# A change to a kernel

A Trainium2 kernel in raw Bass. Each change is traced through the code before it is run; then its result is given, and at the end why.

## The inputs

From the reference program:

~~~python
D_MODEL = 1024
BATCH = 1
SEQ = 1024
DEPTH = 1
DEC_BATCH = 8
DEC_SEQ = 1
PAST_LEN = 1024
PAGE_SIZE = 128
MIX_WIDTH = D_MODEL
HEAD_DIM = 64
CONV_A_WIDTH = MIX_WIDTH // 4
CONV_A_KERNEL = 31
H_DELTA = (3 * MIX_WIDTH) // (8 * HEAD_DIM)
H_FOX = (3 * MIX_WIDTH) // (8 * HEAD_DIM)
DELTA_WIDTH = H_DELTA * HEAD_DIM
FOX_WIDTH = H_FOX * HEAD_DIM
SHORT_CONV = 4
DELTA_CHUNK = 64
Q_BLOCK = 128
FORGET_BIAS_INIT = 2.0
D_FF = ((-(-8 * D_MODEL // 3) + 255) // 256) * 256
SPLITS = [
    CONV_A_WIDTH,
    2 * CONV_A_WIDTH,
    2 * CONV_A_WIDTH + 3 * DELTA_WIDTH,
    2 * CONV_A_WIDTH + 4 * DELTA_WIDTH,
    2 * CONV_A_WIDTH + 4 * DELTA_WIDTH + H_DELTA,
    2 * CONV_A_WIDTH + 4 * DELTA_WIDTH + 2 * H_DELTA,
    2 * CONV_A_WIDTH + 4 * DELTA_WIDTH + 2 * H_DELTA + 3 * FOX_WIDTH,
]
N_IN = SPLITS[-1] + H_FOX
kernel_name = 'hymba_conformer_gdn_fox_step'
~~~

The reference program's inputs, by name, type and shape:

~~~text
x_prompt: float32 [1, 1024, 1024]
x_sample: float32 [8, 1, 1024]
cache_k: float32 [1, 80, 128, 6, 64]
cache_v: float32 [1, 80, 128, 6, 64]
cache_logf: float32 [1, 80, 128, 6]
page_table: int32 [8, 8]
state_conv_a: float32 [1, 8, 30, 256]
state_conv_b: float32 [1, 8, 3, 1152]
state_delta: float32 [1, 8, 6, 64, 64]
w_in: float32 [1, 1024, 3218]
conv_a_w: float32 [1, 31, 256]
conv_a_b: float32 [1, 256]
ln_a_g: float32 [1, 256]
ln_a_b: float32 [1, 256]
conv_b_w: float32 [1, 4, 1152]
a_log: float32 [1, 6]
dt_bias: float32 [1, 6]
norm_b_g: float32 [1, 64]
f_bias: float32 [1, 6]
w_out: float32 [1, 1024, 1024]
g_pre_mix: float32 [1, 1024]
g_post_mix: float32 [1, 1024]
g_pre_ffn: float32 [1, 1024]
g_post_ffn: float32 [1, 1024]
w_gate: float32 [1, 1024, 2816]
w_up: float32 [1, 1024, 2816]
w_down: float32 [1, 2816, 1024]
~~~

## The kernel

This version passes the check below. Parts that the changes do not touch are left out, as marked.

~~~python
from contextlib import ExitStack
import concourse.bass as bass
import numpy as np
from concourse import mybir
F32 = mybir.dt.float32
F32R = mybir.dt.float32r
I32 = mybir.dt.int32
ALU = mybir.AluOpType
ACT = mybir.ActivationFunctionType
AX_X = mybir.AxisListType.X
P = 128
D = 1024
SEQ = 1024
NS = 8
T = SEQ + NS
KD = D // P
NG = 3
TG = T // NG
NT = 12
TT = T // NT
HD = 64
H = 6
PAIRS = H // 2
DW = H * HD
# ... lines 25 to 29 left out
NC = SEQ // P
PAGE = 128
NPAGE = 8
# ... lines 33 to 37 left out
NV = DW + 3 * H
# ... lines 39 to 41 left out
T_A, T_GATE, T_QB, T_KB, T_VB, T_Z, T_QC, T_KC = 0, 2, 4, 7, 10, 13, 16, 19
NEG = -1e30
SCALE = HD ** -0.5
RMS_EPS = 1e-6
# ... lines 46 to 52 left out
O_VTOK = O_CONST + 16640
O_PROJ = O_VTOK + 9 * NV * 4 + 24
O_H = O_PROJ + NPROJ * T * 4
O_W = O_H + 2 * KD * T * 4
# ... lines 57 to 65 stand in the diff
    def __init__(self, nc):
        super().__init__()
# ... lines 68 to 73 left out
def semaphores(nc, ctx, *names):
    got = [nc.alloc_semaphore(n) for n in names]
    ctx.own.extend(got)
    return got
def constants(nc, m):
    off = O_CONST
    def put(name, shape, dt=F32):
        nonlocal off
        t = nc.alloc_sbuf_tensor_at(name, shape, dt, offset=off)
        n = 4
        for s in shape[1:]:
            n *= s
        off += (n + 31) // 32 * 32
        return t
    m.ident = put("ident", [P, P])
    m.cumul = put("cumul", [P, P])
    m.later = put("later", [P, P])
    m.ones = put("ones", [P, P])
    m.head_ones = put("head_ones", [P, P])
# ... lines 93 to 96 left out
    m.head_rows = put("head_rows", [2 * H, H, P])
# ... lines 98 to 100 left out
    m.state = put("state", [P, PAIRS, HD])
    m.eps = put("eps", [P, 4])
    m.gates = put("gates", [P, NC + 1, 3 * H])
    m.pages = put("pages", [1, NS * NPAGE], I32)
    assert off <= O_VTOK, off
def fox_sample_tensors(nc, m):
    at = nc.alloc_sbuf_tensor_at
    m.fs_logf = at("fs_logf", [P, NS, NPAGE, H], F32, offset=O_FOX)
    m.fs_s = at("fs_s", [P, NS, NPAGE, H], F32, offset=O_FOX + NS * NPAGE * H * 4)
# ... lines 110 to 119 stand in the diff
        eng.dma_start(to[:, g], cache[0, bass.ds(page, 1)].rearrange("a t h d -> (a t) (h d)")).then_inc(signal, 16)
def load_and_transpose(nc, m):
    with Phase(nc) as ctx:
        sb = lambda n, s, o, dt=F32: nc.alloc_sbuf_tensor_at(n, s, dt, offset=o)
        m.xT = sb("xT", [P, KD, T], O_PROJ)
# ... lines 125 to 127 left out
        ps = ctx.enter_context(nc.psum_tensor("ps_xT", [P, 2, KD, P], F32))
        ps_cols = ctx.enter_context(nc.psum_tensor("ps_cols", [P, 512], F32))
        const_in, params_in, cols_done, x_turned, x_copied_even, x_spilled = semaphores(
            nc, ctx, "const_in", "params_in", "cols_done", "x_turned", "x_copied_even", "x_spilled")
        x_in = semaphores(nc, ctx, *[f"x_in{n}" for n in range(4)])
        cols_turned, x_copied_odd = semaphores(nc, ctx, "cols_turned", "x_copied_odd")
        x_copied = (x_copied_even, x_copied_odd)
        tiles = NC + 1
        with nc.Block() as block:
            @block.sync
            def _(sp):
                sp.dma_start(m.ident[:], m.tables[0]).then_inc(const_in, 16)
# ... lines 140 to 192 left out
            def _(dve):
                for n in range(0, tiles, 2):
                    w = P if n < NC else NS
                    dve.wait_ge(x_turned, n + 1)
                    dve.tensor_copy(m.xT[:, :, n * P:n * P + w], ps[:, 0, :, 0:w]).then_inc(x_copied_even, 1)
                for c, v in enumerate((RMS_EPS, LN_EPS, 1.0)):
                    dve.memset(m.eps[:, c:c + 1], v).then_inc(cols_done, 1)
                dve.wait_ge(cols_turned, 1)
                dve.tensor_copy(m.cols_a[:], ps_cols[:, 0:N_COLS_A]).then_inc(cols_done, 1)
                dve.tensor_copy(m.cols_b[:], ps_cols[:, P:P + N_COLS_B]).then_inc(cols_done, 1)
class Chain:
    def __init__(self, eng, sem):
        self.eng, self.sem, self.n = eng, sem, 0
    def __call__(self, instruction):
        instruction.then_inc(self.sem, 1)
        self.n += 1
        self.eng.wait_ge(self.sem, self.n)
# ... lines 210 to 222 left out
        last = pe.matmul(ps[:, g, t:t + TT], inv[:, c:c + 1].to_broadcast([TT, P]), m.ident[0:TT, 0:TT], start=True, stop=True)
    return last
def rms_norm(nc, m, tag, src, g, hi, lo, tmp_at):
    with Phase(nc) as ctx:
        sq = nc.alloc_sbuf_tensor_at(f"{tag}_sq", [P, 2, T], F32, offset=tmp_at)
        small = nc.alloc_sbuf_tensor_at(f"{tag}_small", [TT, 3, NT], F32, offset=tmp_at + 2 * T * 4)
        ps_sum = ctx.enter_context(nc.psum_tensor(f"{tag}_ps_sum", [TT, 512], F32))
        ps = ctx.enter_context(nc.psum_tensor(f"{tag}_ps", [P, NG, 512], F32))
        squared, summed, with_eps, rooted, inverted, spread, scaled, hi_done, lo_done, chain = semaphores(
            nc, ctx, *[f"{tag}_{n}" for n in ("squared", "summed", "with_eps", "rooted", "inverted", "spread",
                                              "scaled", "hi_done", "lo_done", "chain")])
        with nc.Block() as block:
            @block.scalar
            def _(act):
                for k in range(KD):
                    if k >= 2:
                        act.wait_ge(summed, k - 1)
                    act.activation(sq[:, k % 2], src[:, k], ACT.Square).then_inc(squared, 1)
                root(act, small, with_eps).then_inc(rooted, 1)
                for k in range(KD):
                    act.wait_ge(scaled, k + 1)
                    act.copy(hi[:, k], sq[:, k % 2]).then_inc(hi_done, 1)
            @block.tensor
            def _(pe):
                for k in range(KD):
                    pe.wait_ge(squared, k + 1)
                    for c in range(NT):
                        last = pe.matmul(ps_sum[:, c:c + 1], sq[:, k % 2, c * TT:(c + 1) * TT], m.ones[:, 0:1],
                                         start=(k == 0 and c == 0), stop=(k == KD - 1), skip_group_check=True)
                    last.then_inc(summed, 1)
                pe.wait_ge(inverted, 1)
                spread_tokens(pe, m, ps, small[:, 1]).then_inc(spread, 1)
            @block.vector
            def _(dve):
                step = Chain(dve, chain)
# ... lines 258 to 277 left out
        at = nc.alloc_sbuf_tensor_at
# ... lines 279 to 284 left out
        ps = [ctx.enter_context(nc.psum_tensor(f"{tag}_ps{s}", [P, NG, 512], F32)) for s in range(2)]
# ... lines 286 to 291 left out
            def _(sp):
                for (col, tiles), t0 in zip(spans, firsts):
                    with sp.Fori(0, tiles // 2) as i:
                        for s in range(2):
                            sp.wait_ge(w_lo_2_ahead, i * 2 + (t0 + s + 1))
                            sp.dma_start(ring.raw[s][:], w.rearrange("(k p) n -> p k n", p=P)[
                                :, :, bass.ds(i * (2 * P) + (col + s * P), P)]).then_inc(w_in[s], 16)
            @block.scalar
            def _(act):
                for (col, tiles), t0 in zip(spans, firsts):
                    with act.Fori(0, tiles // 2) as i:
                        for s in range(2):
                            act.wait_ge(w_in[s], i * 16 + (t0 // 2 + 1) * 16)
                            act.wait_ge(multiplied_2_ahead, i * 2 + (t0 + s + 1))
                            act.copy(ring.hi[s][:], ring.raw[s][:]).then_inc(w_hi, 1)
# ... lines 307 to 338 left out
        at = nc.alloc_sbuf_tensor_at
# ... lines 340 to 342 left out
        ps = ctx.enter_context(nc.psum_tensor("ps_rows", [P, 4, 512], F32))
# ... lines 344 to 349 left out
            def _(pool):
                pool.memset(m.vtok[:, NC], 0.0).then_inc(cleared, 1)
            @block.sync
            def _(sp):
                for k in range(KD):
                    sp.dma_start(raw[:, k, 0:DW + H], w[:, k, COL_VC:N_IN]).then_inc(w_in, 16)
                sp.dma_start(raw[:, :, DW + H:NV], w[:, :, COL_BETA:COL_QC]).then_inc(w_in, 16)
            @block.scalar
            def _(act):
                act.wait_ge(w_in, 16 * (KD + 1))
                for k in range(KD):
                    act.copy(w_hi[:, k], raw[:, k]).then_inc(hi_cut, 1)
# ... lines 362 to 385 left out
def convolve(nc, m):
    with Phase(nc) as ctx:
        at = nc.alloc_sbuf_tensor_at
        off = O_H + KD * T * 4
# ... lines 390 to 404 left out
        small = at("cv_small", [TT, 3, NT * 2 * H], F32, offset=off + 19456)
# ... lines 406 to 426 left out
        with nc.Block() as block:
# ... lines 428 to 567 left out
            def _(pool):
                pool.memset(pad[:, :, 0:KA - 1], 0.0).then_inc(zeroed, 1)
                for b in range(NS):
                    for g in range(NPAGE):
                        page = pool.value_load(m.pages[0:1, b * NPAGE + g:b * NPAGE + g + 1], min_val=0,
                                               max_val=NPHYS - 1)
                        pool.dma_start(m.fs_logf[:, b, g], m.cache_logf[0, bass.ds(page, 1)].rearrange(
                            "a t h -> (a t) h")).then_inc(m.logf_in, 16)
            @block.vector
            def _(dve):
                step = Chain(dve, chain)
# ... lines 579 to 640 left out
def gates(nc, m):
    with Phase(nc) as ctx:
        off = O_H + KD * T * 4
        at = nc.alloc_sbuf_tensor_at
# ... lines 645 to 651 left out
        args, exps, ones, logs, chain, stored, done = semaphores(
# ... lines 653 to 660 left out
        turned, rows_done, own_done, own_spread, later_summed, biased = semaphores(
            nc, ctx, *["gt_" + t for t in ("turned", "rows_done", "own_done", "own_spread", "later_summed", "biased")])
        flat = lambda t: t.rearrange("p b g h -> p (b g h)")
        with nc.Block() as block:
            @block.sync
            def _(sp):
                sp.wait_ge(done, 1)
                sp.dma_start(m.o_f_p[0, 0].rearrange("(c p) h -> p c h", p=P), m.gates[:, 0:NC, 0:H]).then_inc(
                    stored, 16)
                sp.dma_start(m.o_f_s[0, :, 0], m.gates[0:NS, NC, 0:H]).then_inc(stored, 16)
                sp.wait_ge(stored, 32)
# ... lines 672 to 706 left out
            def _(dve):
                step = Chain(dve, chain)
# ... lines 709 to 740 left out
def delta_rule(nc, m):
    with Phase(nc) as ctx:
        off = O_H + KD * T * 4
        def put(name, shape):
            nonlocal off
            t = nc.alloc_sbuf_tensor_at("dl_" + name, shape, F32, offset=off)
            n = 4
            for d in shape[1:]:
                n *= d
            off += (n + 31) // 32 * 32
            return t
# ... lines 752 to 763 left out
        k_decayed = put("k_decayed", [P, H, HD])
        q_exp = put("q_exp", [P, PAIRS, P])
        q_decayed = put("q_decayed", [P, PAIRS, P])
# ... lines 767 to 773 stand in the diff
        btt = lambda e, n: three(2 + 2 * e + n)
        bs = lambda e: three(6 + e)
        half = lambda e: slice(e * HD, (e + 1) * HD)
        LEVELS = 6
        names = ("staged_1", "gate_staged", "cum_ready", "exp_ready", "beta_ready", "prod_ready", "diff_done",
                 "decay_done", "q_exp_done", "beta_used", "lower_done", "qk_done", "lower_turned", "t_init", "tt_init",
# ... lines 780 to 782 left out
        (staged, gate_staged, cum_ready, exp_ready, beta_ready, prod_ready, diff_done, decay_done, q_exp_done,
         beta_used, lower_done, qk_done, lower_turned, t_init, tt_init, kv_turned_1, rhs_done, x_done, y_done,
         tt_done, t_done, w_done, neg_w_done, v_done, v_copied, q_decayed_1, o_done, o_copied_2, s_done,
         s_updated_1, chain, s_zero, final_stored, cums_copied, sequence_set, q_spread, q_used, scored) = semaphores(nc, ctx, *["dl_" + n for n in names])
# ... lines 787 to 799 stand in the diff
                                 m.state[half(e)]).then_inc(final_stored, 16)
                sp.wait_ge(final_stored, 32)
            @block.scalar
            def _(act):
                act.sem_inc(o_copied_2, 2)
                with act.Fori(0, NC) as c:
                    act.wait_ge(kv_turned_1, c + 1)
                    act.wait_ge(q_decayed_1, c + 1)
                    act.copy(qkv[:], m.proj[:, T_QB:T_QB + 9, bass.ds(c * P, P)]).then_inc(staged, 1)
                    act.wait_ge(cums_copied, c + 1)
                    act.wait_ge(s_updated_1, c + 1)
                    act.activation(exps[:], cums[:], ACT.Exp).then_inc(exp_ready, 1)
                    act.copy(sequence[:], m.ident[0:NS, bass.ds(c, 1)]).then_inc(sequence_set, 1)
                    for e in range(2):
                        act.wait_ge(diff_done, c * 2 + (e + 1))
                        act.activation(q_exp[half(e)], bx(e)[half(e)], ACT.Exp).then_inc(q_exp_done, 1)
                        act.activation(decay[:, e], decay[:, e], ACT.Exp).then_inc(decay_done, 1)
# ... lines 817 to 850 left out
            def _(dve):
# ... lines 852 to 856 left out
                with dve.Fori(0, NC) as c:
# ... lines 858 to 876 left out
                    for e in range(2):
# ... lines 878 to 880 left out
                        dve.tensor_tensor(t_tt[:, e, 0], t_tt[:, e, 0], ident3, ALU.add).then_inc(t_init, 1)
                    for lv in range(LEVELS):
                        for e in range(2):
# ... lines 884 to 886 left out
                            dve.tensor_tensor(y[:, e], y[:, e], ident3, ALU.add).then_inc(y_done, 1)
                        if lv == 0:
# ... lines 889 to 893 left out
                            dve.tensor_tensor(rhs[:, :, 0:HD], rows(7), heads(gb[:, H:2 * H]), ALU.mult).then_inc(
# ... lines 895 to 898 left out
                            dve.tensor_tensor(rhs[:, :, HD:P], rows(6), heads(beta_exp[:]), ALU.mult).then_inc(
# ... lines 900 to 906 stand in the diff
                    dve.tensor_reduce(m.fs_s[:].rearrange("p b g h -> p (b g h)")[:, bass.ds(c * (NPAGE * H), NPAGE * H)],
                                      keys[:].rearrange("p g (h d) -> p (g h) d", h=H), AX_X, ALU.add).then_inc(scored, 1)
                    dve.wait_ge(s_done, c * 2 + 2)
                    for e in range(2):
                        dve.tensor_tensor(m.state[half(e)], m.state[half(e)],
# ... lines 912 to 914 left out
                    dve.tensor_tensor(m.state[half(0)], m.state[half(0)], btt(0, 0)[half(0), :, 0:HD], ALU.add).then_inc(
                        s_zero, 1)
                    dve.tensor_tensor(m.state[half(1)], m.state[half(1)], btt(1, 0)[half(1), :, 0:HD], ALU.add).then_inc(
# ... lines 918 to 921 left out
            def _(pe):
                pe.sem_inc(kv_turned_1, 1)
                with pe.Fori(0, NC) as c:
# ... lines 925 to 994 left out
                    for e in range(2):
# ... lines 996 to 1000 left out
                        last.then_inc(o_done, 1)
                    pe.wait_ge(q_used, c + 1)
                    for e in range(2):
                        for i in range(3):
                            last = pe.matmul(btt(e, 0)[half(e), i, 0:HD], k_decayed[:, 2 * i + e], v_new[:, e, i],
                                             start=True, stop=True)
                        last.then_inc(s_done, 1)
def samples(nc, m):
# ... lines 1009 to 1023 stand in the diff
            n = 4
            for d in shape[1:]:
                n *= d
# ... lines 1027 to 1087 stand in the diff
                pe.wait_ge(decay_done, 2)
                for b in range(NS):
                    last = pe.matmul(ps[:, 6, b * 2 * H:(b + 1) * 2 * H], m.ident[0:NS, b:b + 1].to_broadcast([NS, P]),
                                     ab[:], start=True, stop=True)
# ... lines 1092 to 1135 stand in the diff
                    last = pe.transpose(ps[0:H, g, t:t + TT], small[:, 1, c * H:(c + 1) * H], m.ident[0:TT, 0:TT])
# ... lines 1137 to 1150 stand in the diff
                act.activation(ab[:, 0:H], m.gates[0:NS, NC, H:2 * H], ACT.Exp).then_inc(decay_done, 1)
                act.wait_ge(turned, 1)
# ... lines 1153 to 1175 stand in the diff
                                             ALU.max)
                fox_step(last)
                dve.tensor_tensor(peak[:], peak[:], own_all[:], ALU.max).then_inc(peaked, 1)
                dve.wait_ge(peak_turned, 1)
# ... lines 1180 to 1222 stand in the diff
                    dve.wait_ge(spread, i + 1)
# ... lines 1224 to 1238 stand in the diff
        def put(name, shape):
            nonlocal off
            t = nc.alloc_sbuf_tensor_at("fx_" + name, shape, F32, offset=off)
            n = 4
            for d in shape[1:]:
                n *= d
            off += (n + 31) // 32 * 32
            return t
        before = put("before", [P, NC, H])
        neg_c = put("neg_c", [P, H, NC])
        neg_c2 = put("neg_c2", [P, 2, NC])
        q = put("q", [P, SEQ])
        k = put("k", [P, SEQ])
        v = put("v", [P, NC, P])
# ... lines 1253 to 1262 stand in the diff
        (summed_before, cum_done, neg_c_done, staged, pair_done_1, bias_spread, bias_done, s_done, shifted, maxed,
         exp_done, turned, copied_dve, copied_act, pv_done, inv_done, o_scaled, o_turned, y_done, waited,
         mask_done) = semaphores(
             nc, ctx, *["fx_" + n for n in (
# ... lines 1267 to 1272 stand in the diff
        groups, of_unit = [], []
        for u, (e, i) in enumerate(units):
            mine = [(u, b, min(b + 4, i + 1)) for b in range(0, i + 1, 4)]
            of_unit.append(range(len(groups), len(groups) + len(mine)))
# ... lines 1277 to 1283 stand in the diff
                with pool.Fori(0, PAIRS) as j:
                    pool.wait_ge(pair_done_1, j + 1)
                    one = lambda t: t.rearrange("p a t -> p (a t)")
                    pool.tensor_copy(q[:], one(m.proj[:, bass.ds(j + T_QC, 1), 0:SEQ])).then_inc(staged, 1)
                    pool.tensor_copy(k[:], one(m.proj[:, bass.ds(j + T_KC, 1), 0:SEQ])).then_inc(staged, 1)
                    pool.tensor_copy(v[:], m.vtok[:, 0:NC, bass.ds(j * P, P)]).then_inc(staged, 1)
                    pool.tensor_copy(neg_c2[:], neg_c[:, bass.ds(j * 2, 2)]).then_inc(staged, 1)
            @block.tensor
            def _(pe):
# ... lines 1293 to 1295 left out
                pe.matmul(ps_t[0][:, 0:NC * H], m.ones[:], before[:], start=False, stop=True).then_inc(cum_done, 1)
# ... lines 1297 to 1318 left out
                def values(j, u):
                    e, i = units[u]
                    for n in of_unit[u]:
                        pe.wait_ge((copied_dve, copied_act)[n % 2], j * (G // 2) + (n // 2 + 2))
                    for b in range(i + 1):
                        last = pe.matmul(ps_o[e][:, i], pt[u % 2][:, b], v[:, b, half(e)], start=(b == 0), stop=(b == i))
                    last.then_inc(pv_done, 1)
                with pe.Fori(0, PAIRS) as j:
# ... lines 1327 to 1339 left out
                    values(j, U - 1)
                    pe.wait_ge(o_scaled, j * 2 + 2)
                    for b in range(NC):
                        last = pe.transpose(ps_s[b // 4][:, b % 4 * P:(b % 4 + 1) * P], o[:, b], m.ident[:])
                        if b % 4 == 3:
# ... lines 1345 to 1350 stand in the diff
                act.wait_ge(cum_done, 1)
                act.mul(neg_c[:], ps_t[0][:, 0:NC * H].rearrange("p (t h) -> p h t", h=H), -1.0 / SCALE).then_inc(
                    neg_c_done, 1)
                with act.Fori(0, PAIRS) as j:
                    for e in range(2):
                        act.wait_ge(bias_spread, j * 2 + (e + 1))
                        act.copy(bias[e][:], ps_s[e][:]).then_inc(bias_done, 1)
                    for u, (e, i) in enumerate(units):
                        act.wait_ge(maxed, j * U + (u + 1))
                        w = (i + 1) * P
                        act.activation(x[u % 2][:, 0:w], x[u % 2][:, 0:w], ACT.Exp, bias=neg_max[:, u:u + 1], scale=-1.0,
                                       accum_out=total[:, e, i:i + 1]).then_inc(exp_done, 1)
                        for n in of_unit[u]:
                            if n % 2:
                                _, b0, b1 = groups[n]
                                act.wait_ge(turned, j * G + (n + 1))
# ... lines 1367 to 1375 left out
            def _(dve):
# ... lines 1377 to 1383 left out
                with dve.Fori(0, PAIRS) as j:
                    def shift(u):
# ... lines 1386 to 1398 left out
                        dve.tensor_tensor_reduce(x[u % 2][:, 0:w], ps_s[u % 2][:, 0:w], bias[e][:, 0:w], -SCALE, 3e38,
                                                 ALU.add, ALU.min, neg_max[:, u:u + 1]).then_inc(maxed, 1)
                    shift(0)
                    for u in range(U):
                        if u + 1 < U:
                            shift(u + 1)
                        for n in of_unit[u]:
                            if n % 2 == 0:
                                _, b0, b1 = groups[n]
                                dve.wait_ge(turned, j * G + (n + 1))
# ... lines 1409 to 1412 left out
                    for e in range(2):
                        dve.wait_ge(exp_done, j * U + NC * (e + 1))
                        dve.reciprocal(total[:, e], total[:, e]).then_inc(inv_done, 1)
                        dve.wait_ge(inv_done, j * 2 + (e + 1))
# ... lines 1417 to 1422 stand in the diff
        with nc.Block() as block:
            @block.scalar
            def _(act):
                for k in range(KD):
                    act.copy(hi[:, k], src[:, k]).then_inc(hi_cut, 1)
            @block.vector
            def _(dve):
                for k in range(KD):
                    dve.wait_ge(hi_cut, k + 1)
                    dve.tensor_tensor(lo[:, k], src[:, k], hi[:, k].bitcast(F32), ALU.subtract).then_inc(lo_cut, 1)
def add_normed(nc, m, tag, src, g, base, tmp_at, spill=None, rows_out=None):
    with Phase(nc) as ctx:
        sq = nc.alloc_sbuf_tensor_at(f"{tag}_sq", [P, 2, T], F32, offset=tmp_at)
        small = nc.alloc_sbuf_tensor_at(f"{tag}_small", [TT, 3, NT], F32, offset=tmp_at + 2 * T * 4)
        rows = nc.alloc_sbuf_tensor_at(f"{tag}_rows", [P, 2, D], F32, offset=tmp_at + 2 * T * 4 + 160)
        ps_sum = ctx.enter_context(nc.psum_tensor(f"{tag}_ps_sum", [TT, 512], F32))
        ps = ctx.enter_context(nc.psum_tensor(f"{tag}_ps", [P, NG, 512], F32))
# ... lines 1440 to 1447 left out
        with nc.Block() as block:
# ... lines 1449 to 1498 left out
            def _(dve):
                step = Chain(dve, chain)
# ... lines 1501 to 1524 left out
        off = O_FFN
        at = nc.alloc_sbuf_tensor_at
        def put(name, shape, dt=F32):
            nonlocal off
            t = at("ff_" + name, shape, dt, offset=off)
            n = 4
            for d in shape[1:]:
                n *= d
            off += n
            return t
# ... lines 1535 to 1692 left out
    at = nc.alloc_sbuf_tensor_at
# ... lines 1694 to 1703 left out
    m.proj = at("proj", [P, NPROJ, T], F32, offset=O_PROJ)
    project(nc, m, "in", m.w_in[0], ((0, FIRST_TILES), (COL_QC, QC_TILES)), h_hi, h_lo, m.proj)
    m.yT = at("yT", [P, KD, T], F32, offset=O_H)
# ... lines 1707 to 1783 left out
~~~

## The check

Each version is built for the chip and then run in the instruction-level simulator with its race detector on. The run must end, and the outputs must be finite and agree with the reference within bounds. A version can fail by a data race, a semaphore race, a deadlock, NaN or inf, wrong values, a read of memory that it has not written, or a refusal by the build. The simulator fills memory that was never written with NaN and refuses most reads of bytes that still belong to an earlier tile.

## Change 1, to the kernel above

~~~diff
--- before.py
+++ after.py
@@ -57,9 +57,11 @@
 O_END = 229344
 COLS = KD * T * 4
 O_FFN = O_PROJ + 3 * COLS
-O_FOX = O_END - 3 * NS * NPAGE * H * 4 - 512
+O_FOX = O_END - 3 * NS * NPAGE * H * 4 - 1024
 KV_BYTES = NPAGE * DW * 4
-O_KV = (O_PROJ, O_FOX - KV_BYTES, O_FOX - 2 * KV_BYTES)
+O_TAIL_KV = O_FOX - KV_BYTES
+O_VALUES = [O_PROJ, O_TAIL_KV] + [O_PROJ + n * KV_BYTES for n in range(NS - 3)] + [O_TAIL_KV]
+EARLY = 2
 class Mem:
     pass
 class Phase(ExitStack):
@@ -110,10 +112,23 @@
     m.fs_q_rows = at("fs_q_rows", [NS, DW], F32, offset=O_FOX + 2 * NS * NPAGE * H * 4)
     m.fs_own_all = at("fs_own_all", [P, NS * H], F32, offset=O_FOX + 3 * NS * NPAGE * H * 4)
     m.fs_v_cols = at("fs_v_cols", [P, PAIRS, NS], F32, offset=O_FOX + 3 * NS * NPAGE * H * 4 + 192)
-    m.fs_kv = [at(f"fs_kv{s}", [P, NPAGE, DW], F32, offset=o) for s, o in enumerate(O_KV)]
+    off = O_FOX + 3 * NS * NPAGE * H * 4 + 288
+    m.fs_den = at("fs_den", [P, NS * H], F32, offset=off)
+    m.fs_out = at("fs_out", [P, PAIRS, NS, 2], F32, offset=off + 192)
+    m.fs_p = at("fs_p", [P, NS, NPAGE, H], F32, offset=O_FOX + 2 * NS * NPAGE * H * 4)
+    m.fs_keys = at("fs_keys", [P, NPAGE, DW], F32, offset=O_TAIL_KV)
+    m.fs_values = [at(f"fs_values{b}", [P, NPAGE, DW], F32, offset=o) for b, o in enumerate(O_VALUES)]
     m.logf_in = nc.alloc_semaphore("fs_logf_in")
     m.keys_in = nc.alloc_semaphore("fs_keys_in")
     m.values_in = [nc.alloc_semaphore(f"fs_values_in{s}") for s in range(3)]
+def fox_values(pe, m, ps_o, sequences):
+    for b in sequences:
+        pe.wait_ge(m.values_in[min(b, EARLY)], 16 * NPAGE * (max(b - EARLY, 0) + 1))
+        for i in range(PAIRS):
+            for g in range(NPAGE):
+                last = pe.matmul(ps_o[:, i, b], m.fs_values[b][:, g, i * P:(i + 1) * P],
+                                 m.fs_p[:, b, g, 2 * i:2 * i + 2], start=(g == 0), stop=(g == NPAGE - 1))
+    return last
 def load_pages(eng, m, cache, b, to, signal):
     for g in range(NPAGE):
         page = eng.value_load(m.pages[0:1, b * NPAGE + g:b * NPAGE + g + 1], min_val=0, max_val=NPHYS - 1)
@@ -767,7 +782,7 @@
         neg_w = put("neg_w", [P, PAIRS, P])
         v_new = put("v_new", [P, 2, 3, HD])
         sequence = put("sequence", [NS, 1])
-        assert off <= O_KV[1], off
+        assert off <= O_TAIL_KV, off
         ps = ctx.enter_context(nc.psum_tensor("dl_ps", [P, 8, 512], F32))
         three = lambda b: ps[:, b, 0:3 * P].rearrange("p (m t) -> p m t", m=3)
         bx = lambda e: three(e)
@@ -787,13 +802,13 @@
         with nc.Block() as block:
             @block.sync
             def _(sp):
-                load_pages(sp, m, m.cache_k, 0, m.fs_kv[1], m.keys_in)
-                load_pages(sp, m, m.cache_v, 0, m.fs_kv[0], m.values_in[0])
+                load_pages(sp, m, m.cache_k, 0, m.fs_keys, m.keys_in)
+                load_pages(sp, m, m.cache_v, 0, m.fs_values[0], m.values_in[0])
                 for b in range(1, NS + 1):
                     sp.wait_ge(scored, b)
                     if b < NS:
-                        load_pages(sp, m, m.cache_k, b, m.fs_kv[1], m.keys_in)
-                load_pages(sp, m, m.cache_v, 1, m.fs_kv[1], m.values_in[1])
+                        load_pages(sp, m, m.cache_k, b, m.fs_keys, m.keys_in)
+                load_pages(sp, m, m.cache_v, 1, m.fs_values[1], m.values_in[1])
                 sp.wait_ge(s_updated_1, NC + 1)
                 for e in range(2):
                     sp.dma_start(m.o_delta_p[0, 0].rearrange("(m e) k v -> e k m v", e=2)[e],
@@ -900,7 +915,7 @@
                                 rhs_done, 1)
                     dve.wait_ge(m.keys_in, c * (16 * NPAGE) + 16 * NPAGE)
                     dve.wait_ge(q_spread, c + 1)
-                    keys = m.fs_kv[1]
+                    keys = m.fs_keys
                     dve.tensor_tensor(keys[:], keys[:], ps[:, 2, 0:DW].unsqueeze(1).broadcast_to([P, NPAGE, DW]),
                                       ALU.mult).then_inc(q_used, 1)
                     dve.wait_ge(q_used, c + 1)
@@ -1009,15 +1024,17 @@
     with Phase(nc) as ctx:
         off = O_H + KD * T * 4
         at = nc.alloc_sbuf_tensor_at
+        keys = at("ds_keys", [P, 3, NS, PAIRS], F32, offset=off + 12288 + 1536 + 64 + 384)
+        decay_all = at("ds_decay_all", [P, NS, PAIRS], F32, offset=off + 12288 + 1536 + 64 + 384 + 288)
         state = at("ds_state", [P, NS, PAIRS, HD], F32, offset=off)
         x = at("ds_x", [P, NS, PAIRS, HD], F32, offset=off + 6144)
         v_rows = at("ds_v_rows", [NS, DW], F32, offset=off + 12288)
         ab = at("ds_ab", [NS, 2 * H], F32, offset=off + 13824)
         ab_all = at("ds_ab_all", [P, NS, 2 * H], F32, offset=off + 13888)
-        small = at("ds_small", [TT, 3, NT * H], F32, offset=off + 14272)
-        inv_rows = at("ds_inv_rows", [H, T], F32, offset=off + 15136)
+        small = at("ds_small", [TT, 3, NT * H], F32, offset=off + 14720)
+        inv_rows = at("ds_inv_rows", [H, T], F32, offset=off + 15584)
         sq = m.proj[:, T_QB:T_QB + PAIRS]
-        off += 15136 + T * 4 + 32
+        off += 15584 + T * 4 + 32
         def put(name, shape):
             nonlocal off
             t = at("fs_" + name, shape, F32, offset=off)
@@ -1027,61 +1044,46 @@
             off += (n + 31) // 32 * 32
             return t
         N = NS * H
-        s_raw, own_all, v_cols, kv = m.fs_s, m.fs_own_all, m.fs_v_cols, m.fs_kv
-        p = put("p", [P, NS, NPAGE, H])
+        s_raw, own_all, p, den = m.fs_s, m.fs_own_all, m.fs_p, m.fs_den
         peak = put("peak", [P, N])
         top = put("top", [N, 1])
         top_diag = put("top_diag", [N, N])
-        p_own = put("p_own", [P, N])
-        den = put("den", [P, N])
-        out = put("out", [P, PAIRS, NS])
-        assert off <= O_KV[2], off
+        assert off <= O_TAIL_KV, off
         ps = ctx.enter_context(nc.psum_tensor("ds_ps", [P, 8, 512], F32))
-        (states_in, decay_done, turned, rows_done, ab_turned, ab_done, ks_done, ks_used, v_spread, x_chain, o_done,
+        (states_in, decay_done, turned, rows_done, ab_turned, ab_done, keys_scaled, x_ready, x_chain, o_done,
          o_copied, stored, squared, summed, with_eps, rooted, inverted, inv_turned, inv_copied, spread, normed,
          chain) = semaphores(
              nc, ctx, *["ds_" + n for n in (
-                 "states_in", "decay_done", "turned", "rows_done", "ab_turned", "ab_done", "ks_done", "ks_used",
-                 "v_spread", "x_chain", "o_done", "o_copied", "stored", "squared", "summed", "with_eps", "rooted",
+                 "states_in", "decay_done", "turned", "rows_done", "ab_turned", "ab_done", "keys_scaled", "x_ready",
+                 "x_chain", "o_done", "o_copied", "stored", "squared", "summed", "with_eps", "rooted",
                  "inverted", "inv_turned", "inv_copied", "spread", "normed", "chain")])
         (peaked, peak_turned, topped, diag_done, top_spread, shifted, exp_done, added, den_spread, den_copied,
-         values_done, mixed, fox_chain) = semaphores(
+         values_done, fox_chain) = semaphores(
              nc, ctx, *["fs_" + n for n in (
                  "peaked", "peak_turned", "topped", "diag_done", "top_spread", "shifted", "exp_done", "added",
-                 "den_spread", "den_copied", "values_done", "mixed", "chain")])
+                 "den_spread", "den_copied", "values_done", "chain")])
         flat = lambda t: t.rearrange("p b g h -> p (b g h)")
         ps_fox = ps[:, 7]
         ps_o = ps[:, 7, 0:PAIRS * NS * 2].rearrange("p (m b e) -> p m b e", m=PAIRS, b=NS)
         half = lambda e: slice(e * HD, (e + 1) * HD)
         seq_banks = lambda e: ps[:, 3 * e:3 * e + 3].rearrange("p b n -> p (b n)").rearrange(
             "p (b m v) -> p b m v", b=NS, m=PAIRS)
-        per_head = lambda e, c: ab_all[half(e), :, c + e:c + H:2].unsqueeze(3).broadcast_to([HD, NS, PAIRS, HD])
+        per_head = lambda e, c: ab_all[half(e), :, c + e:c + H:2]
         with nc.Block() as block:
             @block.sync
             def _(sp):
-                load_pages(sp, m, m.cache_v, 2, kv[2], m.values_in[2])
                 for e in range(2):
                     for i in range(PAIRS):
                         sp.dma_start(state[half(e), :, i], m.state_delta[0, :, 2 * i + e].rearrange(
                             "b k v -> k b v")).then_inc(states_in, 16)
-                sp.wait_ge(x_chain, 12)
+                sp.wait_ge(x_chain, 5)
                 for e in range(2):
                     for i in range(PAIRS):
                         sp.dma_start(m.o_delta_s[0, :, 2 * i + e].rearrange("b k v -> k b v"),
                                      state[half(e), :, i]).then_inc(stored, 16)
-                for b in range(3, NS):
-                    sp.wait_ge(values_done, b - 2)
-                    load_pages(sp, m, m.cache_v, b, kv[b % 3], m.values_in[b % 3])
                 sp.wait_ge(stored, 96)
             @block.tensor
             def _(pe):
-                def values(b):
-                    pe.wait_ge(m.values_in[b % 3], 16 * NPAGE * (b // 3 + 1))
-                    for i in range(PAIRS):
-                        for g in range(NPAGE):
-                            last = pe.matmul(ps_o[:, i, b], kv[b % 3][:, g, i * P:(i + 1) * P],
-                                             p[:, b, g, 2 * i:2 * i + 2], start=(g == 0), stop=(g == NPAGE - 1))
-                    last.then_inc(values_done, 1)
                 for i in range(PAIRS):
                     last = pe.transpose(ps[0:NS, 3, i * P:(i + 1) * P], m.proj[:, T_VB + i, SEQ:T], m.ident[:])
                 last.then_inc(turned, 1)
@@ -1092,44 +1094,46 @@
                 last.then_inc(ab_turned, 1)
                 pe.wait_ge(peaked, 1)
                 pe.transpose(ps_fox[0:N, 0:P], peak[:], m.ident[:]).then_inc(peak_turned, 1)
-                pe.wait_ge(states_in, 96)
                 pe.wait_ge(rows_done, 1)
                 for e in range(2):
                     for b in range(NS):
                         for i in range(PAIRS):
-                            k = m.proj[half(e), T_KB + i, SEQ + b:SEQ + b + 1].to_broadcast([HD, HD])
-                            last = pe.matmul(seq_banks(e)[half(e), b, i], k, state[half(e), b, i], start=True, stop=True)
-                last.then_inc(ks_done, 1)
-                pe.wait_ge(diag_done, 1)
-                pe.matmul(ps_fox[:, 0:N], m.ones[0:N, :], top_diag[:], start=True, stop=True).then_inc(top_spread, 1)
-                pe.wait_ge(ks_used, 2)
+                            h = 2 * i + e
+                            if e + b + i == 0:
+                                pe.wait_ge(keys_scaled, 5)
+                                pe.wait_ge(states_in, 96)
+                            pe.matmul(seq_banks(e)[half(e), b, i], m.ident[0:NS, b:b + 1].to_broadcast([NS, HD]),
+                                      v_rows[:, h * HD:(h + 1) * HD], start=True, stop=False)
+                            last = pe.matmul(seq_banks(e)[half(e), b, i],
+                                             keys[half(e), 0, b, i:i + 1].to_broadcast([HD, HD]), state[half(e), b, i],
+                                             start=False, stop=True)
+                    last.then_inc(x_ready, 1)
+                    if e == 0:
+                        pe.wait_ge(diag_done, 1)
+                        pe.matmul(ps_fox[:, 0:N], m.ones[0:N, :], top_diag[:], start=True, stop=True).then_inc(
+                            top_spread, 1)
+                for i in range(PAIRS):
+                    pe.wait_ge(squared, i + 1)
+                    for c in range(NT - 1):
+                        pe.matmul(ps[0:TT, 6, c * H + 2 * i:c * H + 2 * i + 2], sq[:, i, c * TT:(c + 1) * TT],
+                                  m.head_ones[:, 0:P:HD], start=True, stop=True)
+                pe.wait_ge(added, 1)
+                pe.matmul(ps_fox[:, 0:N], m.ones[:], den[:], start=True, stop=True).then_inc(den_spread, 1)
+                pe.wait_ge(x_chain, 5)
                 for e in range(2):
                     for b in range(NS):
                         for i in range(PAIRS):
-                            h = 2 * i + e
-                            last = pe.matmul(seq_banks(e)[:, b, i], m.ident[0:NS, b:b + 1].to_broadcast([NS, P]),
-                                             v_rows[:, h * HD:(h + 1) * HD], start=True, stop=True)
-                last.then_inc(v_spread, 1)
-                pe.wait_ge(added, 1)
-                pe.matmul(ps_fox[:, 0:N], m.ones[:], den[:], start=True, stop=True).then_inc(den_spread, 1)
-                pe.wait_ge(x_chain, 12)
-                pe.wait_ge(ab_done, 1)
-                for e in range(2):
-                    for b in range(NS):
-                        for i in range(PAIRS):
-                            last = pe.matmul(ps[half(e), 6 if e else 0, i * NS + b:i * NS + b + 1], state[half(e), b, i],
+                            last = pe.matmul(ps[half(e), 3 * e, i * NS + b:i * NS + b + 1], state[half(e), b, i],
                                              m.proj[half(e), T_QB + i, SEQ + b:SEQ + b + 1], start=True, stop=True)
                 last.then_inc(o_done, 1)
                 pe.wait_ge(den_copied, 1)
-                for b in range(3):
-                    values(b)
+                fox_values(pe, m, ps_o, range(EARLY)).then_inc(values_done, 1)
+                pe.wait_ge(squared, 2 * PAIRS)
+                c = NT - 1
                 for i in range(PAIRS):
-                    pe.wait_ge(squared, i + 1)
-                    for c in range(NT):
-                        last = pe.matmul(ps[0:TT, 3, c * H + 2 * i:c * H + 2 * i + 2], sq[:, i, c * TT:(c + 1) * TT],
-                                         m.head_ones[:, 0:P:HD], start=True, stop=True)
+                    last = pe.matmul(ps[0:TT, 6, c * H + 2 * i:c * H + 2 * i + 2], sq[:, i, c * TT:(c + 1) * TT],
+                                     m.head_ones[:, 0:P:HD], start=True, stop=True)
                 last.then_inc(summed, 1)
-                values(3)
                 pe.wait_ge(inverted, 1)
                 for c in range(NT):
                     g, t = divmod(c * TT, TG)
@@ -1137,14 +1141,12 @@
                 last.then_inc(inv_turned, 1)
                 pe.wait_ge(inv_copied, 1)
                 for i in range(PAIRS):
-                    if i >= 1:
-                        pe.wait_ge(normed, 2 * i - 1)
+                    if i >= 2:
+                        pe.wait_ge(normed, 1)
                     for g in range(NG):
-                        last = pe.matmul(ps[:, g, 0:TG], m.head_rows[0:H, i], inv_rows[:, g * TG:(g + 1) * TG],
-                                         start=True, stop=True)
+                        last = pe.matmul(ps[:, 3 - 3 * (i % 2) + g, 0:TG], m.head_rows[0:H, i],
+                                         inv_rows[:, g * TG:(g + 1) * TG], start=True, stop=True)
                     last.then_inc(spread, 1)
-                for b in range(4, NS):
-                    values(b)
             @block.scalar
             def _(act):
                 act.copy(ab[:, H:2 * H], m.gates[0:NS, NC, 2 * H:3 * H]).then_inc(decay_done, 1)
@@ -1153,23 +1155,35 @@
                 act.copy(v_rows[:], ps[0:NS, 3, 0:DW]).then_inc(rows_done, 1)
                 act.wait_ge(ab_turned, 1)
                 act.copy(ab_all[:].rearrange("p b n -> p (b n)"), ps[:, 6, 0:NS * 2 * H]).then_inc(ab_done, 1)
+                for i in range(PAIRS):
+                    act.activation(sq[:, i, 0:SEQ], m.yT[:, 2 + i, 0:SEQ], ACT.Square).then_inc(squared, 1)
                 act.wait_ge(shifted, 2)
                 act.activation(flat(p[:]), flat(s_raw[:]), ACT.Exp).then_inc(exp_done, 1)
-                act.activation(p_own[:], p_own[:], ACT.Exp).then_inc(exp_done, 1)
+                act.activation(own_all[:], own_all[:], ACT.Exp).then_inc(exp_done, 1)
                 act.wait_ge(o_done, 1)
                 for e in range(2):
-                    last = act.copy(m.yT[half(e), 2:2 + PAIRS, SEQ:T], ps[half(e), 6 if e else 0, 0:PAIRS * NS].rearrange(
+                    last = act.copy(m.yT[half(e), 2:2 + PAIRS, SEQ:T], ps[half(e), 3 * e, 0:PAIRS * NS].rearrange(
                         "p (m b) -> p m b", m=PAIRS)).then_inc(o_copied, 1)
                 act.wait_ge(o_copied, 2)
                 for i in range(PAIRS):
-                    act.activation(sq[:, i], m.yT[:, 2 + i], ACT.Square).then_inc(squared, 1)
+                    act.activation(sq[:, i, SEQ:T], m.yT[:, 2 + i, SEQ:T], ACT.Square).then_inc(squared, 1)
                 root(act, small, with_eps).then_inc(rooted, 1)
+                act.wait_ge(values_done, 1)
+                act.copy(m.fs_out[:, :, 0:EARLY], ps_o[:, :, 0:EARLY])
                 act.wait_ge(inv_turned, 1)
                 act.copy(inv_rows[:].rearrange("p (g t) -> p g t", g=NG), ps[0:H, 0:NG, 0:TG]).then_inc(inv_copied, 1)
             @block.vector
             def _(dve):
                 step = Chain(dve, chain)
                 fox_step = Chain(dve, fox_chain)
+                dve.wait_ge(ab_done, 1)
+                for e in range(2):
+                    k = m.proj[half(e), T_KB:T_KB + PAIRS, SEQ:T].rearrange("p m b -> p b m")
+                    dve.tensor_tensor(keys[half(e), 1], k, per_head(e, H), ALU.mult)
+                    dve.tensor_tensor(keys[half(e), 2], k, per_head(e, 0), ALU.mult).then_inc(keys_scaled, 1)
+                    dve.tensor_copy(decay_all[half(e)], per_head(e, 0)).then_inc(keys_scaled, 1)
+                dve.wait_ge(keys_scaled, 4)
+                dve.tensor_scalar(keys[:, 0], keys[:, 2], -1.0, None, ALU.mult).then_inc(keys_scaled, 1)
                 fox_step(dve.tensor_tensor(flat(s_raw[:]), flat(s_raw[:]), flat(m.fs_logf[:]), ALU.add))
                 for b in range(NS):
                     last = dve.tensor_reduce(peak[:, b * H:(b + 1) * H], s_raw[:, b].rearrange("p g h -> p h g"), AX_X,
@@ -1180,43 +1194,30 @@
                 dve.tensor_reduce(top[:], ps_fox[0:N, 0:P], AX_X, ALU.max).then_inc(topped, 1)
                 dve.wait_ge(topped, 1)
                 dve.tensor_scalar(top_diag[:], m.ident[0:N, 0:N], top[:], None, ALU.mult).then_inc(diag_done, 1)
-                dve.wait_ge(ab_done, 1)
-                dve.wait_ge(ks_done, 1)
-                for e in range(2):
-                    dve.tensor_tensor(x[half(e)], seq_banks(e)[half(e)], per_head(e, 0), ALU.mult).then_inc(ks_used, 1)
                 dve.wait_ge(top_spread, 1)
                 for b in range(NS):
                     last = dve.tensor_tensor(s_raw[:, b], s_raw[:, b], ps_fox[:, b * H:(b + 1) * H].unsqueeze(
                         1).broadcast_to([P, NPAGE, H]), ALU.subtract)
                 last.then_inc(shifted, 1)
-                dve.tensor_tensor(p_own[:], own_all[:], ps_fox[:, 0:N], ALU.subtract).then_inc(shifted, 1)
-                dve.wait_ge(v_spread, 1)
-                dve.wait_ge(ks_used, 2)
+                dve.tensor_tensor(own_all[:], own_all[:], ps_fox[:, 0:N], ALU.subtract).then_inc(shifted, 1)
                 for e in range(2):
-                    dve.tensor_tensor(x[half(e)], seq_banks(e)[half(e)], x[half(e)], ALU.subtract).then_inc(x_chain, 1)
-                dve.wait_ge(x_chain, 2)
-                for e in range(2):
-                    dve.tensor_tensor(x[half(e)], x[half(e)], per_head(e, H), ALU.mult).then_inc(x_chain, 1)
-                dve.wait_ge(x_chain, 4)
-                for e in range(2):
-                    keys = m.proj[half(e), T_KB:T_KB + PAIRS, SEQ:T].rearrange("p m b -> p b m").unsqueeze(3)
-                    dve.tensor_tensor(x[half(e)], x[half(e)], keys.broadcast_to([HD, NS, PAIRS, HD]),
-                                      ALU.mult).then_inc(x_chain, 1)
-                for e in range(2):
-                    dve.tensor_tensor(state[half(e)], state[half(e)], per_head(e, 0), ALU.mult).then_inc(x_chain, 1)
-                dve.wait_ge(x_chain, 8)
-                for e in range(2):
-                    dve.tensor_tensor(state[half(e)], state[half(e)], x[half(e)], ALU.add).then_inc(x_chain, 2)
+                    dve.wait_ge(x_ready, e + 1)
+                    dve.tensor_tensor(x[half(e)], seq_banks(e)[half(e)], keys[half(e), 1].unsqueeze(3).broadcast_to(
+                        [HD, NS, PAIRS, HD]), ALU.mult).then_inc(x_chain, 1)
+                dve.tensor_tensor(state[:], state[:], decay_all[:].unsqueeze(3).broadcast_to([P, NS, PAIRS, HD]),
+                                  ALU.mult).then_inc(x_chain, 1)
+                dve.wait_ge(x_chain, 3)
+                dve.tensor_tensor(state[:], state[:], x[:], ALU.add).then_inc(x_chain, 2)
                 dve.wait_ge(exp_done, 2)
                 for b in range(NS):
                     last = dve.tensor_reduce(den[:, b * H:(b + 1) * H], p[:, b].rearrange("p g h -> p h g"), AX_X, ALU.add)
                 last.then_inc(added, 1)
                 dve.wait_ge(den_spread, 1)
-                fox_step(dve.tensor_tensor(den[:], ps_fox[:, 0:N], p_own[:], ALU.add))
+                fox_step(dve.tensor_tensor(den[:], ps_fox[:, 0:N], own_all[:], ALU.add))
                 dve.sem_inc(den_copied, 1)
                 fox_step(dve.reciprocal(den[:], den[:]))
                 dve.wait_ge(summed, 1)
-                dve.tensor_scalar(small[:, 0], ps[0:TT, 3, 0:NT * H], 1.0 / HD, RMS_EPS, ALU.mult, ALU.add).then_inc(
+                dve.tensor_scalar(small[:, 0], ps[0:TT, 6, 0:NT * H], 1.0 / HD, RMS_EPS, ALU.mult, ALU.add).then_inc(
                     with_eps, 1)
                 inverse_root(dve, step, small, rooted).then_inc(inverted, 1)
                 for i in range(PAIRS):
@@ -1224,15 +1225,10 @@
                     tile = m.yT[:, 2 + i]
                     group = tile.rearrange("p (g t) -> p g t", g=NG)
                     dve.scalar_tensor_tensor(out=group, in0=group, scalar=m.cols_b[:, NORM_B_G:NORM_B_G + 1],
-                                             in1=ps[:, 0:NG, 0:TG], op0=ALU.mult, op1=ALU.mult).then_inc(normed, 1)
+                                             in1=ps[:, 3 - 3 * (i % 2):6 - 3 * (i % 2), 0:TG], op0=ALU.mult,
+                                             op1=ALU.mult).then_inc(normed, 1)
                     dve.wait_ge(normed, 2 * i + 1)
                     dve.tensor_tensor(tile, tile, m.proj[:, T_Z + i], ALU.mult).then_inc(normed, 1)
-                dve.wait_ge(values_done, NS)
-                for e in range(2):
-                    of_heads = lambda t: t[half(e), :].rearrange("p (b m e) -> p e m b", m=PAIRS, e=2)[:, e]
-                    fox_step(dve.tensor_tensor(out[half(e)], v_cols[half(e)], of_heads(p_own), ALU.mult))
-                    fox_step(dve.tensor_tensor(out[half(e)], out[half(e)], ps_o[half(e), :, :, e], ALU.add))
-                    dve.tensor_tensor(m.yT[half(e), 5:8, SEQ:T], out[half(e)], of_heads(den), ALU.mult).then_inc(mixed, 1)
 def fox_prompt(nc, m):
     with Phase(nc) as ctx:
         off = O_H + KD * T * 4
@@ -1253,10 +1249,11 @@
         bias = [put(f"bias{e}", [P, SEQ]) for e in range(2)]
         x = [put(f"x{s}", [P, SEQ]) for s in range(2)]
         pt = [put(f"pt{s}", [P, NC, P]) for s in range(2)]
-        o = put("o", [P, NC, P])
         neg_max = put("neg_max", [P, 16])
         total = put("total", [P, 2, NC])
-        assert off <= O_END
+        assert off <= O_TAIL_KV, off
+        o = nc.alloc_sbuf_tensor_at("fx_o_rows", [P, NC, P], F32, offset=O_PROJ + (NS - 3) * KV_BYTES)
+        assert (NS - 3) * KV_BYTES + NC * P * 4 <= T_QC * T * 4
         ps_s = [ctx.enter_context(nc.psum_tensor(f"fx_s{s}", [P, 2 * 512], F32)) for s in range(2)]
         ps_t = [ctx.enter_context(nc.psum_tensor(f"fx_t{s}", [P, 512], F32)) for s in range(2)]
         ps_o = [ctx.enter_context(nc.psum_tensor(f"fx_o{e}", [P, NC, HD], F32)) for e in range(2)]
@@ -1267,6 +1264,7 @@
                  "summed_before", "cum_done", "neg_c_done", "staged", "pair_done_1", "bias_spread", "bias_done",
                  "s_done", "shifted", "maxed", "exp_done", "turned", "copied_dve", "copied_act", "pv_done",
                  "inv_done", "o_scaled", "o_turned", "y_done", "waited", "mask_done")])
+        sample_values, sample_mixed = semaphores(nc, ctx, "fx_sample_values", "fx_sample_mixed")
         half = lambda e: slice(e * HD, (e + 1) * HD)
         units = [(e, i) for e in range(2) for i in reversed(range(NC))]
         U = len(units)
@@ -1277,7 +1275,12 @@
             groups += mine
         G = len(groups)
         assert G % 2 == 0
+        ps_sample = ps_s[0][:, 0:PAIRS * NS * 2].rearrange("p (m b e) -> p m b e", m=PAIRS, b=NS)
         with nc.Block() as block:
+            @block.sync
+            def _(sp):
+                for b in range(EARLY, NS):
+                    load_pages(sp, m, m.cache_v, b, m.fs_values[b], m.values_in[EARLY])
             @block.gpsimd
             def _(pool):
                 pool.wait_ge(neg_c_done, 1)
@@ -1345,6 +1348,7 @@
                             last.then_inc(o_turned, 1)
                     pe.wait_ge(y_done, j * 2 + 2)
                     pe.sem_inc(pair_done_1, 1)
+                fox_values(pe, m, ps_sample, range(EARLY, NS)).then_inc(sample_values, 1)
             @block.scalar
             def _(act):
                 act.sem_inc(copied_act, 1)
@@ -1417,6 +1421,16 @@
                         dve.wait_ge(pv_done, j * U + NC * (e + 1))
                         dve.tensor_tensor(o[:, :, half(e)], ps_o[e][:], total[:, e].unsqueeze(2).broadcast_to(
                             [P, NC, HD]), ALU.mult).then_inc(o_scaled, 1)
+                step = Chain(dve, sample_mixed)
+                out = m.fs_out
+                dve.wait_ge(sample_values, 1)
+                dve.tensor_copy(out[:, :, EARLY:NS], ps_sample[:, :, EARLY:NS])
+                for e in range(2):
+                    of_heads = lambda t: t[half(e), :].rearrange("p (b m e) -> p e m b", m=PAIRS, e=2)[:, e]
+                    step(dve.tensor_tensor(m.fs_v_cols[half(e)], m.fs_v_cols[half(e)], of_heads(m.fs_own_all), ALU.mult))
+                    step(dve.tensor_tensor(out[half(e), :, :, e], out[half(e), :, :, e], m.fs_v_cols[half(e)], ALU.add))
+                    step(dve.tensor_tensor(m.yT[half(e), 5:8, SEQ:T], out[half(e), :, :, e], of_heads(m.fs_den),
+                                           ALU.mult))
 def split(nc, m, src, hi, lo):
     with Phase(nc) as ctx:
         hi_cut, lo_cut = semaphores(nc, ctx, "y_hi_cut", "y_lo_cut")
~~~

### Trace

1. Hunks in order.
 - Offsets: `O_FOX` moves 512 bytes lower. `O_TAIL_KV` and eight-entry `O_VALUES` replace `O_KV`, and `EARLY = 2`.
 - `fox_sample_tensors`: adds `fs_den`, `fs_out`, `fs_p`, `fs_keys` and eight `fs_values`. `fox_values` is new and waits on `values_in[min(b, 2)]`.
 - `delta_rule`: buffers renamed, space assert tightened.
 - `samples`: `ds_keys` and `ds_decay_all` are new. `small` and `inv_rows` move. v and -decay*k*state are fused in PSUM banks 0-5. Sums move to bank 6, o to banks 0 and 3, and spread alternates banks 3-5 and 0-2. Only sequences 0 and 1 are mixed here.
 - `fox_prompt`: `o` moves into the projection area, a sync block loads sequences 2 to 7, PE multiplies them after its loop, and DVE mixes at the end.

2. Bytes. NS*NPAGE*H*4 = 1536, so the three arrays take 4608. `O_FOX` = 229344 - 4608 - 1024 = 223712, and `O_TAIL_KV` = 223712 - 12288 = 211424. Past `O_FOX`: `own_all` at 4608, `v_cols` at 4800 (96 bytes), `den` at 4896 (192), `out` at 5088 to 5280, below 5632. `fs_p` covers `fs_q_rows`, whose printed use belongs to the earlier `delta_rule`. In `samples`, `ab_all` ends at 14272, keys at 14560, decay at 14656; `small` spans 14720 to 15584 and `inv_rows` ends at 19712. No overlap. `delta_rule`'s limit drops from 211936 to 211424, but some of its `put` lines are left out, so its total cannot be formed.

3. Do the value pages destroy live projections? Sequences 2 to 6 take `O_PROJ` + 0 to 61440, and `o` takes 61440 to 65536. T_QC starts at 16*1032*4 = 66048, so the fox q and k tiles survive. The tiles underneath (A, gate, QB, KB, VB, Z) are last used in `samples` or before. Sequence 7 reuses sequence 1's tail buffer, read in `samples`. The overlay is sound if the omitted Block/Phase exits order the phases.

4. `keys_scaled` in `samples`: each e adds 2 (the `keys[..., 2]` operation and the decay copy), giving 4. DVE waits 4, and the negation makes 5. PE waits 5 and `states_in` 96. The unsignalled `keys[..., 1]` write precedes an increment on the same strict-FIFO engine. Inputs `k` and `per_head` start on the same half, so DVE's quadrant rule is met.

5. Arithmetic of the fused group: identity column b broadcast to [8,64] against `v_rows` gives v. `start=False` then adds -decay*k*state. Each pair is finished before the next `start=True`, so clearing the bank's has_written bits hurts no open sum; the Trainium skill's PSUM page describes clearing as bits only, not data. x times beta*k, then state*decay + x, is the old result.

6. Can the two row positions collide? For e=1 the first matmul reads rows 0-7 and the second rows 64-127, both into partitions 64-127 of banks 3-5. The PSUM page warns of different row tiles of one tiling mode in one bank and quadrant. Here K is 8 and then 64, so whether these count as one mode is not settled by the printed lines. It remains a secondary risk.

7. PE/DVE order. `x_ready` reaches 1 after e=0. PE then waits `diag_done`, which DVE raises after `peak_turned`, already issued earlier by PE. `top_spread` follows, DVE shifts, then waits `x_ready` 1 and 2. `x_chain` runs 1, 2, 3, then +2 to 5. SP and PE wait 5. No cycle. State is updated only after `x_ready` 2, so PE has finished reading it.

8. Banks. Bank 3's `v_rows` read is closed by `rows_done`, and bank 6's `ab` read by `ab_done` through `keys_scaled`. The o outputs overwrite banks 0 and 3 after `x_chain` 5. Transposes into banks 0-2 come after `inverted`, behind `o_copied` and squared 6. Spread i=0 uses 3-5, i=1 uses 0-2 after `inv_copied`, and i=2 waits `normed` 1, i=0's PSUM read.

9. Early squares: ACT writes columns 0:1024 of QB, while o reads 1024:1032. Chunks 0 to 10 end at 946; chunk 11 (946 to 1032) waits `squared` 6 = three early plus three late. Bank 7's den is read before `den_copied`; then `fox_values` overwrites it and `values_done` admits ACT's copy into `fs_out`. These close.

10. `fox_prompt` tail. PE's `y_done` wait frees `ps_s[0]` before `ps_sample`. DVE waits `sample_values`. The unsignalled `tensor_copy` into `out` is followed by a Chain step, whose wait follows a later DVE instruction, before `out` is read. `fs_den` was inverted in `samples`, and `own_all` holds the exponentials. Values are right if the pages have landed.

11. Have they? SP runs `for b in range(EARLY, NS): load_pages(sp, m, m.cache_v, b, m.fs_values[b], m.values_in[EARLY])`. That is 6*8 = 48 DMAs, each +16 on `values_in[2]`, with no wait between them. PE waits 128 for b=2, 256 for b=3, 512 for b=5 and 768 for b=7.
 Which increments can make 128? Any: the DMA page says completion is not FIFO per issuing engine, and that several DMAs in flight on one semaphore can satisfy an intermediate count before an earlier one landed. Increments from pages of b=3 can fill in for an unfinished page of b=2. Only 768 is unambiguous, and it comes last.

12. Does something else order them? SP waits on nothing in the new block, so no load is gated by a PE wait. The long PAIRS loop before `fox_values` makes late landing unlikely in time, but no semaphore from the loads passes through that loop. The removed code had `sp.wait_ge(values_done, b - 2)` and three rotating semaphores, so each semaphore had one sequence's loads outstanding; `keys_in` is still gated by `scored`. Waits for `values_in[0]` and `[1]` are full totals and sound.

13. Weighing. Arithmetic, layout and engine handshakes trace clean. The fault met by structure on every schedule is the prefix wait on `values_in[2]` with 48 ungated DMAs outstanding: a wait that different increments can meet. Behind it are the row-tile question of step 6 and the unseen `delta_rule` total. A pass would require the detector to accept same-queue order, or the late wait, as sufficient. The forecast is a semaphore race.

Verdict before the run: it fails with a semaphore race (chance of passing: 33 in 100).

### Result

The version failed with a semaphore race.

~~~text
SemaphoreRace: PE (I-6525) waits for semaphore $104 fs_values_in2 >= 128, which can be met by SP (I-5457) (incremented it to 16), SP (I-5471) (incremented it to 32), SP (I-5485) (incremented it to 48), SP (I-5499) (incremented it to 64), SP (I-5513) (incremented it to 80), SP (I-5527) (incremented it to 96), SP (I-5541) (incremented it to 112), SP (I-5555) (incremented it to 128) and also by SP (I-6017) (incremented it to 656), SP (I-6031) (incremented it to 672), SP (I-6045) (incremented it to 688), SP (I-6059) (incremented it to 704), SP (I-6073) (incremented it to 720), SP (I-6087) (incremented it to 736), SP (I-6101) (incremented it to 752), SP (I-6115) (incremented it to 768): on hardware the wait may pass after either.
~~~

## Trying a fix

Steps 11 to 13 found this: the PE wait for 128 on `fs_values_in2` can be met by SP's increments to 16 through 128, or by later ones, printed here as 656 through 768, from ungated loads. A repair must count all 768 before sequence 2 is read.

~~~diff
--- before.py
+++ after.py
@@ -124,5 +124,5 @@
 def fox_values(pe, m, ps_o, sequences):
     for b in sequences:
-        pe.wait_ge(m.values_in[min(b, EARLY)], 16 * NPAGE * (max(b - EARLY, 0) + 1))
+        pe.wait_ge(m.values_in[min(b, EARLY)], 16 * NPAGE * (NS - EARLY if b >= EARLY else 1))
         for i in range(PAIRS):
             for g in range(NPAGE):
~~~

Sequences 2 to 7 now wait for 16 * 8 * 6 = 768, the sum of all 48 increments, so no uncounted increment remains; sequences 0 and 1 keep their full totals of 128. SP's loads wait on nothing in that block, so no deadlock arises, and no space is added. The build and its asserts were passed. The row positions of step 6 and the tail's numerical result, which the message does not cover, remain as risks. Chance of passing: 82 in 100.

The patched version passed the check.

The run confirms that the repaired wait passes the check; the patched version was not run on a chip. The patch cures the fault. It gives up overlap in part: PE cannot multiply sequence 2 while later sequences' pages are still landing. "A repair must count all 768" is false: a semaphore per sequence, each waited for at 128, would also name the pages.

## Why change 1 failed

The deciding rule is the Trainium skill's DMA page: completion is not FIFO per issuing engine, so a count below the full total does not name which pages landed. Where all the increments are DMAs' and the waiting engine knows none of them complete yet, as here, an uncounted increment is safe only when ordered after the wait or after the counted ones, and these loads had neither order. Before the change, `values_done` gated each reuse of a rotating semaphore. On a chip PE could multiply pages not yet landed, which is possible rather than certain.

The trace in hindsight. The forecast was right. Step 11 decided it, with the counts 48, 128 and 768 that hold on recount; step 12 rightly found no ordering through the PAIRS loop.

Step 2 is false in saying that `fs_q_rows` has a "printed use" in `delta_rule`: the printed lines only place that tensor, and every use of it is left out. That `fs_p` may cover it therefore rested on lines not shown.

Step 1 is false in "Only sequences 0 and 1 are mixed here": `samples` now only multiplies their pages and copies the sums to `m.fs_out`. The own value and `m.fs_den` are applied to all eight sequences at the end of `fox_prompt`, as step 1's next bullet and step 10 have it.

The patched version passed with the fused group unchanged, so the check accepts step 6's pair; whether a chip does is not run. The same pass settles step 2's `delta_rule` assert, whose `put` lines are left out. Step 3's overlay rested on the left-out Block and Phase exits.

To carry over. When a change lets several DMAs run ungated on one semaphore, check every wait below the full total: a prefix count does not name which transfers landed, even when one queue issued them in order.
